# A change to a kernel

A Trainium2 kernel in raw Bass. Each change is traced through the code before it is run; then its result is given, and at the end why.

## The inputs

From the reference program:

~~~python
D_MODEL = 2048
BATCH = 1
SEQ = 256
DEPTH = 1
N_MIXERS = 3
N_HEADS = 16
HEAD_DIM = D_MODEL // N_HEADS
D_FF = 4 * D_MODEL
CONV_WIDTH = 31
MOBA_BLOCK = 256
MOBA_TOPK = 3
MOBA_Q_CHUNK = 16
FOX_Q_BLOCK = 128
NORM_EPS = 1e-6
NEG_INF = -1e30
LAYER_MIXERS = tuple(i % N_MIXERS for i in range(DEPTH))
N_CONV = LAYER_MIXERS.count(0)
N_MOBA = LAYER_MIXERS.count(1)
N_FOX = LAYER_MIXERS.count(2)
HEAD_DIM_2 = 128
N_HEADS_A = D_MODEL // 256
N_KV_A = max(1, N_HEADS_A // 4)
N_HEADS_B = D_MODEL // 256
GRID_W = 64
NA_ROWS = 8
NA_COLS = 16
Q_BLOCK = 128
ROPE_THETA = 10000.0
ROPE_AXIS_DIM = HEAD_DIM_2 // 2
D_FF_2 = -(-(8 * D_MODEL) // (3 * 256)) * 256
IN_SPLITS = (
    N_HEADS_A * HEAD_DIM_2,
    N_KV_A * HEAD_DIM_2,
    N_KV_A * HEAD_DIM_2,
    N_HEADS_B * HEAD_DIM_2,
    N_HEADS_B * HEAD_DIM_2,
    N_HEADS_B * HEAD_DIM_2,
    D_MODEL,
    D_MODEL,
)
D_IN = sum(IN_SPLITS)
_drawn_inputs = setup_inputs
def setup_inputs(seed=0):
    out = dict(first_inputs(seed))
    for name, value in second_inputs(seed + 1).items():
        if name != "x":
            out[name + "_2"] = value
    return out
def setup_inputs(seed=0):
    import zlib
    import numpy as np
    out = dict(_drawn_inputs(seed))
    spreads = {}
    factors = {'norm1_g': 4.596,
     'norm2_g': 3.33,
     'conv_b_in': 4.764,
     'conv_ln_g': 4.229,
     'conv_ln_b': 4.739,
     'conv_b_out': 2.927,
     'b_ada_2': 5.749,
     'norm1_w_2': 8.0,
     'q_norm_w_2': 8.0,
     'k_norm_w_2': 8.0,
     'nat_rpb_2': 51.242,
     'norm2_w_2': 6.909,
     'conv_dw_b': 3.667}
    for name, (base, spread) in spreads.items():
        noise = np.random.default_rng([zlib.crc32(name.encode()), seed]).standard_normal(out[name].shape)
        drawn = base * np.exp(spread * noise) if base else spread * noise
        out[name] = jnp.asarray(drawn.astype(out[name].dtype))
    for name, factor in factors.items():
        out[name] = (out[name] * factor).astype(out[name].dtype)
    return out
~~~

## The kernel

This version passes the check below. Parts that the changes do not touch are left out, as marked.

~~~python
from collections import deque
from contextlib import ExitStack
import numpy as np
import concourse.bass as bass
from concourse import mybir
F32 = mybir.dt.float32
F32R = mybir.dt.float32r
ALU = mybir.AluOpType
ACT = mybir.ActivationFunctionType
AX = mybir.AxisListType
D = 2048
S = 256
NKT = D // 128
TAPS = 31
PAD = TAPS - 1
EPS = 1e-6
SCALE = 128.0 ** -0.5
NSTAGE = 6
NPAIR = 3
NSCR = 7
# ... lines 21 to 42 left out
class Engine:
    def __init__(self, api, sem):
        self.api, self.sem, self.n, self.queue, self.waited = api, sem, 0, [], {}
    def wait(self, *after):
        need = {}
        for sem, value in after:
            if value > need.get(id(sem), (sem, 0))[1]:
                need[id(sem)] = (sem, value)
        for key, (sem, value) in need.items():
            if value > self.waited.get(key, 0):
                self.waited[key] = value
                self.queue.append((self.api.wait_ge, (sem, value), {}, None, 0))
    def put(self, fn, *args, after=(), signal=True, **kw):
        self.wait(*after)
        if signal:
            self.n += 1
        self.queue.append((fn, args, kw, self.sem if signal else None, 1))
        return (self.sem, self.n)
    def load(self, out, src, line, after=()):
        self.wait(*after)
        line[1] += 16
        self.queue.append((self.api.dma_start, (out, src), {}, line[0], 16))
        return (line[0], line[1])
    def run(self):
        for fn, args, kw, sem, k in self.queue:
            made = fn(*args, **kw)
            if sem is not None:
                made.then_inc(sem, k)
class Ring:
    def __init__(self, bufs):
        self.bufs, self.freed, self.i = bufs, [[] for _ in bufs], 0
    def take(self):
        n = len(self.bufs)
        i = next(k % n for k in range(self.i, self.i + n) if self.freed[k % n] is not None)
        self.i = i + 1
        after, self.freed[i] = self.freed[i], None
        return i, self.bufs[i], list(after)
    def any_free(self):
        return any(f is not None for f in self.freed)
    def n_free(self):
        return sum(f is not None for f in self.freed)
    def give(self, i, *tokens):
        self.freed[i] = list(tokens)
def build_program(nc, a, out):
    ctx = ExitStack()
    with ctx:
        def sb(name, shape, dt=F32):
            return ctx.enter_context(nc.sbuf_tensor(name, shape, dt))
        def sem(name):
            return ctx.enter_context(nc.semaphore(name))
        stage = sb("stage", [128, NSTAGE, 2, 512])
        with nc.sbuf_tensor("stage2", [128, NFIRST - NSTAGE, 2, 512], F32) as stage2:
            pass
        whi = sb("whi", [128, NPAIR, 2, 512], F32R)
        wlo = sb("wlo", [128, NPAIR, 2, 512], F32R)
        X = sb("X", [128, 2, D])
        with nc.sbuf_tensor("hx", [128, 2 * NKT, S], F32) as hx:
            pass
        hhi = sb("hhi", [128, NKT, S], F32R)
        hlo = sb("hlo", [128, NKT, S], F32R)
        R3 = sb("R3", [128, 2, 2, D])
        G = sb("G", [128, 2, D])
# ... lines 105 to 110 stand in the diff
        PB = sb("PB", [128, 112])
        PC = sb("PC", [128, 112])
        rope = sb("rope", [128, 2, 2, 64])
        qkw = sb("qkw", [128, 2, 128])
        CS = sb("CS", [128, 2, NKT])
        MC = sb("MC", [128, 4, 2, NKT])
        ST = sb("ST", [128, 64])
        with nc.sbuf_tensor("DW", [128, 4, 124], F32) as DW:
            pass
        mask = sb("mask", [128, 2, S])
        with nc.sbuf_tensor("R2f", [128, 9216], F32) as R2f:
            pass
        with nc.sbuf_tensor("uhi", [128, NKT, S], F32R) as uhi:
            with nc.sbuf_tensor("ulo", [128, NKT, S], F32R) as ulo:
                pass
        banks = [ctx.enter_context(nc.psum_tensor(f"bank{i}", [128, 512], F32)) for i in range(8)]
        T = Engine(nc.tensor, sem("s_pe"))
        V = Engine(nc.vector, sem("s_dve"))
        A = Engine(nc.scalar, sem("s_act"))
        P = Engine(nc.gpsimd, sem("s_pool"))
        Y = Engine(nc.sync, sem("s_sp"))
# ... lines 132 to 138 left out
        misc = Ring(banks[6:8])
        tiles = Ring([scr[:, i, :] for i in range(NSCR)])
# ... lines 141 to 144 left out
        t = P.put(nc.gpsimd.memset, ident[:, :], 0.0)
        P.put(nc.gpsimd.memset, ones[:, :], 1.0)
        P.put(nc.gpsimd.memset, ST[:, 60:61], EPS)
# ... lines 148 to 150 left out
        consts = P.put(nc.gpsimd.affine_select, out=ident[:, :], in_=ident[:, :], compare_op=ALU.not_equal,
                       fill=1.0, base=0, pattern=[[-1, 128]], channel_multiplier=1, after=[t])
        eps = ST[:, 60:61]
        raw = {}
        def rows(name, src, at, n, key):
# ... lines 156 to 158 left out
            buf, ln, _ = raw[key]
            raw[key][2] = (Y if key == "Z" else P).load(buf[at:at + n, 0:128], src, ln)
# ... lines 161 to 191 left out
        def param_columns(key, dst, n):
            buf, _, loaded = raw[key]
# ... lines 194 to 198 left out
        buf, _, loaded = raw["Z"]
        b, bank, free = misc.take()
# ... lines 201 to 204 left out
        tasks, slow = deque(), deque()
# ... lines 206 to 223 left out
        def later(n, task):
            delayed.append((tile_no[0] + n, task))
# ... lines 226 to 271 left out
        def start_loads():
            while loaded_upto[0] < len(stream) and earlier_in_slot(loaded_upto[0]) < consumed[0]:
# ... lines 274 to 277 left out
                src = stream[i]["src"]
# ... lines 279 to 289 left out
        def consume():
# ... lines 291 to 298 left out
            elif it["kind"] == "w":
# ... lines 300 to 303 left out
                hi = A.put(nc.scalar.activation, whi[:, j, :, :], slots[s], ACT.Copy,
                           after=[landed] + free)
                E, api = (P, nc.gpsimd) if it["pool"] else (V, nc.vector)
                lo = E.put(api.tensor_tensor, wlo[:, j, :, :], slots[s],
# ... lines 308 to 310 left out
            else:
# ... lines 312 to 326 left out
                        m["last"] = V.put(nc.vector.tensor_scalar, m["buf"][1], w, c, None, ALU.mult,
                                          after=[landed, m["cond"]] + m["buf"][2])
                    else:
                        m["last"] = V.put(nc.vector.scalar_tensor_tensor, out=m["buf"][1], in0=w, scalar=c,
                                          in1=m["buf"][1], op0=ALU.mult, op1=ALU.add, after=[landed, m["last"]])
                    stage_free[s] = [m["last"]]
                if kt == 15:
                    if m.get("wait"):
# ... lines 335 to 343 left out
        mod_cols = {}
# ... lines 345 to 356 left out
            m["last"] = P.put(nc.gpsimd.tensor_tensor, m["buf"][1], m["buf"][1], buf, ALU.add,
                              after=[t, m["last"]])
# ... lines 359 to 367 left out
                m["last"] = T.put(nc.tensor.matmul, groups[m["group"]][j][0:1, :], c, w[:, j * 512:(j + 1) * 512],
                                  start=(kt == 0), stop=(kt == N_MOD_PE - 1), signal=(j == 1),
                                  after=[landed, m["cond"]] + m["free"])
# ... lines 371 to 373 left out
                m["last"] = V.put(nc.vector.scalar_tensor_tensor, out=m["buf"][1], in0=w, scalar=c,
                                  in1=m["buf"][1], op0=ALU.mult, op1=ALU.add, after=[landed, m["last"]])
# ... lines 376 to 383 left out
                m["last"] = V.put(nc.vector.tensor_tensor, row, row, groups[m["group"]][j][0:1, :], ALU.add,
                                  after=[t, rows])
            group_free[m["group"]] = [m["last"]]
        def mod_columns(m, bank, t):
            block, k, q = m["block"], m["norm"], m["q"]
            n = 2 * block + k
            sc, sh = (MC[:, n, j, 4 * q:4 * q + 4] for j in range(2))
            bias = [biases[block][:, 48 * k + 16 * j + 4 * q:48 * k + 16 * j + 4 * q + 4] for j in range(2)]
# ... lines 392 to 399 left out
        def mod_end(m):
# ... lines 401 to 403 left out
            block = m["block"]
            i, buf, _ = m["buf"]
            made = m["last"]
            def finish(last, task):
# ... lines 408 to 412 left out
                if m["aside"]:
                    later(2, whole)
                else:
                    whole()
            if not m["pair"]:
                which, half = m["chunk"] // 2, m["chunk"] % 2
                for q in range(2 * half, 2 * half + 2):
                    b, bank, free = misc.take()
                    t = T.put(nc.tensor.matmul, bank[:, :], ones[:, :], buf[:, (q % 2) * 512:(q % 2) * 512 + 512],
                              start=True, stop=True, after=[made, consts] + free)
                    def add(q=q, b=b, bank=bank, t=t):
                        g = G[:, which // 3, q * 512:(q + 1) * 512]
                        gate_chunk[(block, which, q)] = V.put(
                            nc.vector.scalar_tensor_tensor, out=g, in0=bank[:, :], scalar=1.0 - block, in1=g,
                            op0=ALU.add, op1=ALU.add, after=[t, gate_bias[(block, which)]])
                        misc.give(b, gate_chunk[(block, which, q)])
                    finish(q % 2, add)
            else:
                b, bank, free = misc.take()
                for j in range(8):
                    t = T.put(nc.tensor.matmul, bank[:, j:j + 1], buf[:, j * 128:(j + 1) * 128], ones[:, 0:1],
                              start=True, stop=True, after=[made, consts] + free)
                finish(True, lambda: misc.give(b, mod_columns(m, bank, t)))
            m["ring"].give(i, t)
        def gate_bias_load(block, which, after):
            name = ("mod_b", "b_ada_2")[block]
            gate_bias[(block, which)] = Y.load(
                G[:, which // 3, :], a[name][:, which * D:(which + 1) * D].to_broadcast([128, D]),
                line(f"s_gb{block}{which}"), after=after)
        sumsq = {}
        def square_sum(tok, q, after):
            i, buf, free = tiles.take()
            t = A.put(nc.scalar.activation, buf, X[:, tok, q * 512:(q + 1) * 512], ACT.Square,
                      accum_out=ST[:, tok * 4 + q:tok * 4 + q + 1], after=[after] + free + list(sumsq.get("read", [])))
            tiles.give(i, t)
            sumsq[(tok, q)] = t
        def rstd_of_sums():
            t = [V.put(nc.vector.tensor_reduce, ST[:, 8 + tok:9 + tok], ST[:, 4 * tok:4 * tok + 4], AX.X, ALU.add,
                       after=[sumsq[(tok, q)] for q in range(4)]) for tok in range(2)]
            sumsq["read"] = t
            t = [A.put(nc.scalar.activation, ST[:, 10 + tok:11 + tok], ST[:, 8 + tok:9 + tok], ACT.Sqrt, bias=eps,
                       scale=1.0 / D, after=[t[tok], consts]) for tok in range(2)]
            return [V.put(nc.vector.reciprocal, ST[:, 12 + tok:13 + tok], ST[:, 10 + tok:11 + tok],
                          after=[t[tok]]) for tok in range(2)]
        def split(hi_out, lo_out, exact, after, free, rounded=None):
            if rounded is None:
                hi = A.put(nc.scalar.activation, hi_out, exact, ACT.Copy, after=list(after) + free)
            else:
                hi = rounded()
# ... lines 462 to 468 stand in the diff
                i, buf, free = tiles.take()
                t = V.put(nc.vector.tensor_scalar, buf, X[:, tok, q * 512:(q + 1) * 512],
                          ST[:, 12 + tok:13 + tok], None, ALU.mult, after=[rstd[tok]] + free)
# ... lines 472 to 489 stand in the diff
                kt = 4 * q + 2 * half
# ... lines 491 to 509 stand in the diff
        def x_quarter(q):
            scaled = scale_rows(q, first["rstd"])
            for half in range(2):
                b, bank, free = misc.take()
                for k in range(2):
                    for tok in range(2):
                        kk = 2 * half + k
                        t = T.put(nc.tensor.transpose, bank[:, k * 256 + tok * 128:k * 256 + tok * 128 + 128],
                                  scaled[tok][1][:, kk * 128:(kk + 1) * 128], ident[:, :],
                                  after=[scaled[tok][2], consts] + free)
                kt = 4 * q + 2 * half
                x_columns[kt] = A.put(nc.scalar.activation, hx[:, kt:kt + 2, :],
                                      bank[:, :].rearrange("p (k n) -> p k n", k=2), ACT.Copy, after=[t])
                misc.give(b, x_columns[kt])
            for i, _, _ in scaled:
                tiles.give(i, t)
        def modulate_quarter(q):
            cols = [mod_cols[(0, 0, q)], mod_cols[(0, 1, q)]]
            for kt in range(4 * q, 4 * q + 4):
                h, after = hx[:, kt, :], cols + [x_columns[kt - kt % 2]]
                if kt % 2:
                    t = A.put(nc.scalar.activation, h, h, ACT.Identity, scale=MC[:, 0, 0, kt:kt + 1],
                              bias=MC[:, 0, 1, kt:kt + 1], after=after)
                else:
                    t = V.put(nc.vector.tensor_scalar, h, h, MC[:, 0, 0, kt:kt + 1], MC[:, 0, 1, kt:kt + 1],
                              ALU.mult, ALU.add, after=after)
                h_ready[kt] = [t]
        pe_list = []
        def chunk(w, col, row0, nkt, lhs, ready, epilogue, pool=False, kt0=0, third=False):
            c = dict(w=w, col=col, row0=row0, nkt=nkt, lhs=lhs, ready=ready, epilogue=epilogue, kt0=kt0, pool=pool, third=third)
            return [dict(c=c, t=t, kind="w", pool=bool(pool) and t % pool == pool - 1,
                         src=w[row0 + 256 * t:row0 + 256 * (t + 1), col:col + 512]) for t in range(nkt // 2)]
        def mod_pairs(block, norm, q, aside=False, soon=False, then=None):
            w = a[("mod_w", "w_ada_2")[block]][0].rearrange("r (w n) -> r w n", w=6)
            m = dict(block=block, norm=norm, q=q, pair=True, cond=(cond, cond2)[block], aside=aside, soon=soon)
            if then is not None:
                m["then"] = then
            return [dict(kind="m", mod=m, t=t, src=w[128 * t:128 * (t + 1), 3 * norm:3 * norm + 2, 512 * q:512 * (q + 1)])
                    for t in range(NKT)]
        def gate_tiles(block, which, half, aside=False, then=None, wait=False):
            w = a[("mod_w", "w_ada_2")[block]][0]
            ch = 2 * which + half
            m = dict(block=block, chunk=ch, pair=False, cond=(cond, cond2)[block], aside=aside, soon=False, wait=wait)
            if then is not None:
                m["then"] = then
            return [dict(kind="m", mod=m, t=t, src=w[128 * t:128 * (t + 1), ch * 1024:(ch + 1) * 1024])
                    for t in range(NKT)]
        def mix(main, extra):
            o, n = [], 0
            for i, it in enumerate(main):
                o.append(it)
                want = (i + 1) * len(extra) // len(main)
                o += extra[n:want]
                n = want
            return o
        n_chunk = [0]
        def pe_tile(g):
# ... lines 567 to 585 left out
            hi, lo = c["lhs"]
# ... lines 587 to 590 left out
            done = {}
            for n, (k, tok) in enumerate(order):
# ... lines 593 to 596 left out
                first, last = kt == 0, kt == c["nkt"] - 1
# ... lines 598 to 626 left out
        def conv_in_chunk(p, third=False):
            c = dict(w=w_ci, nkt=NKT, lhs=(hx, hx), ready=h_ready, epilogue=conv_in_epilogue(p), kt0=0,
                     third=third, done_tiles={})
            src = w_ci.rearrange("(t p) (h n) -> p t h n", p=128, h=2)
            return [dict(c=c, t=t, kind="n", packed=True,
                         src=src[:, 2 * t:2 * t + 2, :, 256 * p:256 * (p + 1)]) for t in range(NKT // 2)]
        def to_lhs(src_bufs, kt0, dst, ready, free_lhs):
            hi_t, lo_t = dst
            for half in range(2):
                b, bank, free = misc.take()
                for k in range(2):
                    for tok in range(2):
                        kk = 2 * half + k
                        _, buf, made = src_bufs[tok]
# ... lines 641 to 643 left out
                hi, lo = split(hi_t[:, kt:kt + 2, :], lo_t[:, kt:kt + 2, :],
# ... lines 645 to 654 left out
        for tok in range(2):
# ... lines 656 to 670 left out
        def tap_dve(ct, j, out, first, after):
            if first:
                bias = PA[:, 48 + ct:49 + ct] if j == 0 else 0.0
# ... lines 674 to 677 left out
        def dve_job(cts):
# ... lines 679 to 689 left out
            def end_late():
                b, bank, _ = job["bank"]
# ... lines 692 to 703 left out
            def end_early():
                b, bank, _ = job["bank"]
# ... lines 706 to 725 left out
        def diags_ahead(ct, lo, hi_, read=()):
# ... lines 727 to 729 left out
        def pe_job(ct):
            job = {}
            def part(lo, hi_):
# ... lines 733 to 740 left out
                def end():
                    if ct < LN_EARLY:
                        conv_done[ct] = A.put(nc.scalar.activation, CV[:, ct, :], bank[:, 0:S], ACT.Identity,
                                              bias=PA[:, 48 + ct:49 + ct], after=[t, params["A"]])
# ... lines 745 to 770 left out
        def evacuate(pair, done, func=ACT.Copy):
# ... lines 772 to 776 left out
        def conv_in_epilogue(p):
            def start(pair, done, free_group):
                def first():
# ... lines 780 to 782 left out
                    def turn():
# ... lines 784 to 786 left out
                        two = state["two"] = [misc.take(), misc.take()]
                        for gate in (1, 0):
                            _, bank, free = two[gate]
                            for k in range(2):
                                for tok in range(2):
                                    kk = 2 * gate + k
                                    _, buf, made = got[tok]
# ... lines 794 to 806 left out
                    def sigmoids():
                        two = state["two"]
                        gates_in = state["gates"]
                        state["sig"] = i, sig, free = tiles.take()
                        for k in range(2):
                            ct = 2 * p + k
                            state["sigmoid"] = A.put(nc.scalar.activation, sig[:, k * S:(k + 1) * S],
                                                     two[1][1][:, k * S:(k + 1) * S], ACT.Sigmoid,
                                                     bias=PA[:, 32 + ct:33 + ct],
                                                     after=[gates_in, params["A"]] + free)
                        misc.give(two[1][0], state["sigmoid"])
                    def gated():
                        b, bank, _ = state["two"][0]
                        i, sig, _ = state["sig"]
# ... lines 821 to 839 left out
        def ln_square(n, t):
# ... lines 841 to 847 left out
            first, last = count == 1, count == ln["of_squares"]
# ... lines 849 to 899 left out
        def layer_norm():
# ... lines 901 to 906 left out
            t = V.put(nc.vector.scalar_tensor_tensor, out=va[:, 0:S], in0=ln["squares"][1][:, 0:S], scalar=1.0 / D,
                      in1=va[:, 0:S], op0=ALU.mult, op1=ALU.subtract, after=[t, ln["spread"]])
            misc.give(ln["sums"][0], shift)
            misc.give(ln["squares"][0], t)
            t = A.put(nc.scalar.activation, va[:, S:2 * S], va[:, 0:S], ACT.Sqrt, bias=eps, scale=1.0, after=[t])
            A.put(nc.scalar.activation, ST[:, 62:63], eps, ACT.Silu, after=[consts])
# ... lines 913 to 915 left out
            def shifted(ct):
                cv = CV[:, ct:ct + 2, :]
                ln["shifted", ct] = V.put(nc.vector.tensor_tensor, cv, cv, shifts, ALU.subtract,
                                          after=[shift, ln["d", ct], ln["d", ct + 1], ln["total"]])
            shifted(0)
            r = V.put(nc.vector.reciprocal, va[:, 0:S], va[:, S:2 * S], after=[t])
            def scale(ct):
                cv = CV[:, ct:ct + 2, :]
                ln["scaled", ct] = V.put(nc.vector.tensor_tensor, cv, cv, factors, ALU.mult,
                                         after=[r, ln["shifted", ct]])
                if ct == NKT - 2:
                    tiles.give(im, ln["scaled", ct])
                    tiles.give(iv, ln["scaled", ct])
            def finish(ct):
                if ct + 2 < NKT:
                    shifted(ct + 2)
                    scale(ct + 2)
                i, buf, free = tiles.take()
                for k in range(2):
                    e = A.put(nc.scalar.activation, buf[:, k * S:(k + 1) * S], CV[:, ct + k, :], ACT.Silu,
                              scale=PA[:, 64 + ct + k:65 + ct + k], bias=PA[:, 80 + ct + k:81 + ct + k],
                              after=[ln["scaled", ct]] + free)
                s_ready[ct] = s_ready[ct + 1] = split(hhi[:, ct:ct + 2, :], hlo[:, ct:ct + 2, :],
                                                      buf.rearrange("p (k n) -> p k n", k=2), [e],
                                                      [conv_in_read[0], conv_done[PE_JOBS[1]]])
                tiles.give(i, s_ready[ct][1])
            scale(0)
            for ct in pairs:
                tasks.append(lambda ct=ct: finish(ct))
        x_ready = {}
        def residual_epilogue(q, block, which, last=True):
            def start(pair, done, free_group):
                def first():
                    freed = []
                    for tok in range(2):
                        i, buf, free = tiles.take()
                        after = [done[tok]] + free
                        src = pair[tok][:, :]
                        t = V.put(nc.vector.tensor_tensor, buf, src, G[:, which // 3, q * 512:(q + 1) * 512], ALU.mult,
                                  after=after + [gate_chunk[(block, which, q)]])
                        freed.append(t)
                        xs = X[:, tok, q * 512:(q + 1) * 512]
# ... lines 958 to 965 stand in the diff
        x_free = [[]]
        def add_output_bias(half):
            for q in (2 * half, 2 * half + 1):
                i, buf, free = tiles.take()
                t = P.put(nc.gpsimd.tensor_tensor, buf, bout[:, q * 512:(q + 1) * 512],
                          G[:, 0, q * 512:(q + 1) * 512], ALU.mult, after=[gate_chunk[(0, 2, q)]] + bout_in + free)
                for tok in range(2):
                    xs = X[:, tok, q * 512:(q + 1) * 512]
                    t2 = P.put(nc.gpsimd.tensor_tensor, xs, xs, buf, ALU.add, after=[t, h_scaled[(q, tok)]])
                tiles.give(i, t2)
                x_free[0] = [t2]
        conv_in_read = [None]
        seq = []
        w_ci = a["conv_w_in"][0]
        ci = [conv_in_chunk(p, third=(p == 0)) for p in range(8)]
        def modulated(q):
            tasks.append(lambda: modulate_quarter(q))
            if q > 1:
                tasks.append(lambda: diags_ahead(PE_JOBS[0], 16 * (q - 2), min(16 * q - 16, TAPS)))
        early = [mod_pairs(0, 0, q, soon=True, then=lambda q=q: modulated(q)) for q in range(4)]
        seq += early[0]
        for q in range(3):
            seq += mix([it for c in ci[0:3] for it in c[2 * q:2 * q + 2]], early[q + 1])
# ... lines 989 to 991 left out
        mods = mod_pairs(0, 1, 0, aside=True)
        for half in range(2):
            mods += gate_tiles(0, 2, half, aside=True, then=lambda half=half: at_tail.append(lambda: add_output_bias(half)))
        for q in range(1, 3):
            mods += mod_pairs(0, 1, q, aside=True)
        seq += mix(rest[:-8], mods[:N_MOD_IN - 5]) + mix(rest[-8:], mods[N_MOD_IN - 5:N_MOD_IN])
        n_conv_in = n_native = 64
        n_first[0] = len(seq)
        co = []
        for q in range(4):
            co += chunk(a["conv_w_out"][0], q * 512, 0, NKT, (hhi, hlo), s_ready,
                        residual_epilogue(q, 0, 2))
        last = mod_pairs(0, 1, 3, aside="PE")
        some = mods[N_MOD_IN:N_MOD_IN + N_MOD_TAIL]
        tail = last[0:2] + some[0:3] + [last[2], some[3], last[3], some[4]] + last[4:N_MOD_PE]
        seq += tail + co[:3] + mix(co[3:N_MOD_OUT], last[N_MOD_PE:] + mods[N_MOD_IN + N_MOD_TAIL:]) + co[N_MOD_OUT:]
        n_tail = n_first[0] = n_first[0] + len(tail)
        h2_ready, marks = {}, {}
        mlp = []
        def part_epilogue(make, kt0, ready, key):
            def start(pair, done, free_group):
                def first():
                    bufs = make(pair, done, free_group)
                    if bufs is not None:
                        later(L_LHS, lambda: to_lhs(bufs, kt0, (uhi, ulo), ready, [marks[key]] if key else []))
                tasks.append(first)
            return start
        def relu_squared(pair, done, free_group):
            got = evacuate(pair, done, ACT.Relu)
            free_group(got[0][2], got[1][2])
            return [(i, buf, V.put(nc.vector.tensor_tensor, buf, buf, buf, ALU.mult, after=[t]))
                    for i, buf, t in got]
        u_parts = []
        for p in range(4):
            ready = {}
            u_parts.append(ready)
            key = ("w2", p - 1) if p else "convread"
            for c in range(4):
                mlp += chunk(a["mlp_w1"][0], (4 * p + c) * 512, 0, NKT, (hhi, hlo), h2_ready,
                             part_epilogue(relu_squared, 4 * c, ready, key), pool=3)
            for q in range(4):
                mlp += chunk(a["mlp_w2"][0], q * 512, p * D, NKT, (uhi, ulo), ready,
                             residual_epilogue(q, 0, 5, last=(p == 3)), pool=3)
            mlp[-1]["mark"] = ("w2", p)
        mods = gate_tiles(0, 5, 0) + gate_tiles(0, 5, 1)
# ... lines 1037 to 1043 stand in the diff
        head_ready = {}
        w_in = a["w_in_2"][0]
        def rotate(tok, dst, src, after, free):
            n = src.shape[1]
            sv = src.rearrange("p h (d e) -> p h d e", e=2)
            dv = dst.rearrange("p h (d e) -> p h d e", e=2)
            cos = rope[:, 0:1, tok, :].to_broadcast([128, n, 64])
            sin = rope[:, 1:2, tok, :].to_broadcast([128, n, 64])
            i, tmp, free_t = tiles.take()
            tv = tmp[:, 0:n * 64].rearrange("p (h d) -> p h d", h=n)
            t2v = tmp[:, 256:256 + n * 64].rearrange("p (h d) -> p h d", h=n)
            tt = nc.vector.tensor_tensor
            t1 = V.put(tt, dv[:, :, :, 0], sv[:, :, :, 0], cos, ALU.mult, after=after + free)
            t2 = V.put(tt, tv, sv[:, :, :, 1], sin, ALU.mult, after=after + free_t)
            t3 = V.put(tt, dv[:, :, :, 1], sv[:, :, :, 0], sin, ALU.mult, after=after + free)
            t4 = V.put(tt, t2v, sv[:, :, :, 1], cos, ALU.mult, after=after + free_t)
            V.put(tt, dv[:, :, :, 0], dv[:, :, :, 0], tv, ALU.subtract, after=[t1, t2])
            t6 = V.put(tt, dv[:, :, :, 1], dv[:, :, :, 1], t2v, ALU.add, after=[t3, t4])
            tiles.give(i, t6)
            return t6
        def head_norm(got, n, which):
            state = {}
            def views(tok):
                _, buf, _ = got[tok]
                st = [ST[:, 16 + 12 * tok + 4 * k:16 + 12 * tok + 4 * k + n] for k in range(3)]
# ... lines 1069 to 1071 left out
            def squares(tok):
                j, sq, free = tiles.take()
                state[tok] = [j, sq, None]
                h3, s3, st = views(tok)
                t = V.put(nc.vector.tensor_tensor, s3, h3, h3, ALU.mult, after=[got[tok][2]] + free)
                state[tok][2] = V.put(nc.vector.tensor_reduce, st[0], s3, AX.X, ALU.add, after=[t])
            def roots():
                for tok in range(2):
                    _, _, st = views(tok)
                    state[tok][2] = A.put(nc.scalar.activation, st[1], st[0], ACT.Sqrt, bias=eps, scale=1.0 / 128,
                                          after=[state[tok][2], consts])
            def scale(tok):
                h3, s3, st = views(tok)
                t = V.put(nc.vector.reciprocal, st[2], st[1], after=[state[tok][2]])
                for h in range(n):
                    t2 = V.put(nc.vector.scalar_tensor_tensor, out=s3[:, h, :], in0=h3[:, h, :],
                               scalar=st[2][:, h:h + 1], in1=qkw[:, which, :], op0=ALU.mult, op1=ALU.mult,
# ... lines 1089 to 1102 left out
        def heads_to_slots(got, n, dst0):
            for half in range((n + 1) // 2):
                b, bank, free = misc.take()
                for k in range(2):
                    for tok in range(2):
                        kk = 2 * half + k
                        _, buf, made = got[tok]
# ... lines 1110 to 1123 left out
        def proj_epilogue(ci):
            def start(pair, done, free_group):
                def first():
# ... lines 1127 to 1134 left out
                    if ci < 3:
                        n, which = (4, 0) if ci < 2 else (2, 1)
# ... lines 1137 to 1169 left out
        def load_biases():
            after = [marks[("w2", 3)], marks["gates_read"]]
            ln_b = line("s_rpb")
            for h in range(8):
                for rq in range(4):
                    dst = bias_of(h)[64 * (rq % 2):64 * (rq % 2) + 64, rq // 2, :].rearrange("p (r c) -> p r c", r=4)
                    src = bass.AP(a["nat_rpb_2"].tensor, h * 465 + (7 - rq) * 31 + 15 - 63, [[1, 64], [31, 4], [1, 64]])
# ... lines 1177 to 1190 left out
        def att_scores(h):
# ... lines 1192 to 1202 left out
            if h < 8:
                src, made, scale = bank3, t, SCALE
                t = V.put(nc.vector.tensor_reduce, mx, src, AX.X, ALU.max, after=[made] + old)
            else:
                p3 = p.rearrange("p (t n) -> p t n", t=2)
                made = V.put(nc.vector.scalar_tensor_tensor, out=p3, in0=bank3, scalar=SCALE, in1=bias_of(h - 8),
                             op0=ALU.mult, op1=ALU.add, after=[t, bias_ready[h - 8]] + free_p)
                src, scale = p3, 1.0
# ... lines 1211 to 1213 left out
            for qt in range(2):
                e = A.put(nc.scalar.activation, p3[:, qt, :], src[:, qt, :], ACT.Exp, bias=ng[:, qt:qt + 1],
                          scale=scale, accum_out=sm[:, qt:qt + 1], after=[t, made] + free_p + old)
# ... lines 1217 to 1223 left out
        def att_turn(h):
            j, p3, made = att[h]["p"]
# ... lines 1226 to 1235 left out
        def att_values(h):
            j, pt, made = att[h]["pt"]
# ... lines 1238 to 1263 left out
        seq += proj[:-28] + mix(proj[-28:], gate_tiles(1, 2, 0, wait=True))
# ... lines 1265 to 1282 left out
        def merge_b(q):
            def start(pair, done, free_group):
                def first():
                    got, bufs = [], []
                    for tok in range(2):
                        s = R3[:, 1, tok, q * 512:(q + 1) * 512]
                        m = R3[:, 0, tok, q * 512:(q + 1) * 512]
                        t = V.put(nc.vector.tensor_tensor, s, pair[tok][:, :], s, ALU.mult,
                                  after=[done[tok], sg_ready[(1, tok, q)]])
                        got.append(t)
                        t = V.put(nc.vector.tensor_tensor, m, m, s, ALU.add, after=[t, sg_ready[("m", tok, q)]])
                        bufs.append((None, m, t))
                    free_group(*got)
                    later(L_LHS, lambda: to_lhs(bufs, 4 * q, (uhi, ulo), m_ready, [marks["slots_read"][0], marks["slots_read"][1]]))
                tasks.append(first)
            return start
        oab = []
        for q in range(4):
            oab += chunk(a["w_oa_2"][0], q * 512, 0, 8, (hhi, hlo), yk_ready, merge_a(q))
            oab += chunk(a["w_ob_2"][0], q * 512, 0, 8, (hhi, hlo), yk_ready, merge_b(q), kt0=8)
# ... lines 1303 to 1306 left out
        seq += oab[:8] + mix(oab[8:], gate_tiles(1, 2, 1)) + wo
        h4_ready = {}
        def silu_gate(pair, done, free_group):
            marks["silu"] = evacuate(pair, done, ACT.Silu)
            free_group(*[t for _, _, t in marks["silu"]])
        def times_up(pair, done, free_group):
            o = []
            for tok, (i, buf, t) in enumerate(marks["silu"]):
                o.append((i, buf, V.put(nc.vector.tensor_tensor, buf, pair[tok][:, :], buf, ALU.mult,
                                        after=[done[tok], t])))
            free_group(*[t for _, _, t in o])
            return o
        ffn = []
        c0 = 0
        for p, n in enumerate((4, 4, 3)):
            ready = {}
            key = ("down", p - 1) if p else "wo"
            for c in range(n):
                ffn += chunk(a["w_ffn_gate_2"][0], (c0 + c) * 512, 0, NKT, (hhi, hlo), h4_ready,
                             part_epilogue(silu_gate, 0, ready, None))
                ffn += chunk(a["w_ffn_up_2"][0], (c0 + c) * 512, 0, NKT, (hhi, hlo), h4_ready,
                             part_epilogue(times_up, 4 * c, ready, key))
            for q in range(4):
                ffn += chunk(a["w_ffn_down_2"][0], q * 512, c0 * 512, 4 * n, (uhi, ulo), ready,
                             residual_epilogue(q, 1, 5, last=(p == 2)))
            ffn[-1]["mark"] = ("down", p)
            c0 += n
# ... lines 1334 to 1340 stand in the diff
        n2 = n1 + len(co)
        n3 = n2 + len(mlp)
        n4 = n3 + len(proj)
        n5 = n4 + len(oab) + len(wo)
        n6 = n5 + len(ffn)
        assert n6 == len(pe_list)
        def load_x():
            x_in.append(Y.load(X[:, :, :], a["x"][0].rearrange("(t p) n -> p t n", p=128), line("s_x")))
        def load_gates():
            gate_bias_load(0, 2, [])
            gate_bias_load(0, 5, [])
            bout_in.append(Y.load(bout, a["conv_b_out"].to_broadcast([128, D]), line("s_bout")))
        beside[6] = load_x
        beside[90] = load_gates
        start_loads()
        def products(lo, hi_):
            for g in range(lo, hi_):
                pe_tile(g)
                if "mark" in pe_list[g]:
                    marks[pe_list[g]["mark"]] = pe_done[-1]
                if g == hi_ - 6 and lo:
                    warm = A.put(nc.scalar.activation, ST[:, 61:62], eps, ACT.Sqrt, after=[consts])
# ... lines 1363 to 1373 stand in the diff
            run_one()
        products_of.freed[2] = list(params.values()) + [cond]
        products(0, n1)
        conv_in_read[0] = pe_done[-1]
        def tail_item():
            if consumed[0] < n_tail:
                consume()
        assert not halves
        while tasks:
            tasks.popleft()()
            if len(tasks) == 3:
                break
        tail_item()
        tail_item()
        while misc.n_free() < 2:
            run_one()
        while tasks:
# ... lines 1391 to 1403 left out
        while tasks or delayed:
# ... lines 1405 to 1413 left out
        while tasks or delayed:
# ... lines 1415 to 1417 left out
        A.put(nc.scalar.activation, ST[:, 61:62], eps, ACT.Sqrt, after=[consts])
# ... lines 1419 to 1429 left out
        marks["R3_free"] = [marks["bout_read"]] + accs.freed[1] + accs2.freed[0] + accs2.freed[1] + \
            products_of.freed[0] + products_of.freed[1] + products_of.freed[2]
        del accs.bufs[1:], accs.freed[1:]
        load_biases()
        products(n3, n4)
        flush()
        split_y()
        marks["slots_read"] = yk_ready[15]
        gate_bias_load(1, 2, [att[("st", 15)][0]])
        gate_bias_load(1, 5, [att[("st", 15)][0]])
        for task in ends_waiting:
            later(4, task)
        products(n4, n5)
        norm_phase(3, h4_ready, pe_done[-1])
        fw = R3[:, 0, 0, :]
        fw_in = Y.load(fw, a["final_w_2"].rearrange("(a n) -> a n", a=1).to_broadcast([128, D]), line("s_fw"),
# ... lines 1446 to 1460 stand in the diff
        def _(e):
            Y.run()
        @block.gpsimd
        def _(e):
            P.run()
        @block.scalar
        def _(e):
            A.run()
        @block.vector
        def _(e):
            V.run()
        @block.tensor
        def _(e):
            T.run()
def shape_constants():
# ... lines 1476 to 1484 left out
def kernel(**inputs):
# ... lines 1486 to 1495 left out
    for name, v in given.items():
        arrays[f"in_{name}"] = v
        args[name] = nc.dram_tensor(f"in_{name}", v.shape, _mybir.dt.from_np(v.dtype), kind="ExternalInput").ap()
    out = nc.dram_tensor("out_0", (1, S, D), F32, kind="ExternalOutput").ap()
# ... lines 1500 to 1502 left out
~~~

## The check

Each version is built for the chip and then run in the instruction-level simulator with its race detector on. The run must end, and the outputs must be finite and agree with the reference within bounds. A version can fail by a data race, a semaphore race, a deadlock, NaN or inf, wrong values, a read of memory that it has not written, or a refusal by the build. The simulator fills memory that was never written with NaN and refuses most reads of bytes that still belong to an earlier tile. The race detector takes semaphore waits and drains, with what follows from them, as order. Queue order serves between TensorE's matmuls and transposes, except in the row-tile case below; on another engine it does not order a compute instruction's write after an earlier compute instruction's read, whatever the distance. It also counts as data races, when nothing orders them, two engines on one PSUM bank and 32-partition quadrant, reads included; two matmuls from different row tiles of one tiling mode into one bank and quadrant; and two Pool instructions in which different Q7 cores both read or both write the same 16 partitions, the cores being counted from each operand's start partition. A wait on an engine's compute instruction covers its earlier compute instructions. Most reads of SBUF or PSUM bytes last written under another tensor's name are refused, padding included.

## Change 1, to the kernel above

~~~diff
--- before.py
+++ after.py
@@ -105,6 +105,7 @@
         scr = sb("scr", [128, NSCR, 512])
         acc = sb("acc", [128, 1024])
         ident = sb("ident", [128, 128])
+        dg = sb("dg", [128, 2, 128])
         ones = sb("ones", [128, 128])
         flip = sb("flip", [128, 128])
         PA = sb("PA", [128, 112])
@@ -462,7 +463,21 @@
             lo = V.put(nc.vector.tensor_tensor, lo_out, exact, hi_out.bitcast(F32), ALU.subtract,
                        after=list(after) + [hi] + free)
             return hi, lo
-        h_scaled, scaled_rows = {}, {}
+        h_scaled, partial, std = {}, {}, {}
+        dg_read = []
+        def partial_sums():
+            for tok in range(2):
+                t = V.put(nc.vector.tensor_reduce, ST[:, 8 + tok:9 + tok], ST[:, 4 * tok:4 * tok + 3], AX.X, ALU.add,
+                          after=[sumsq[(tok, q)] for q in range(3)])
+                partial[tok] = V.put(nc.vector.tensor_scalar, ST[:, 14 + tok:15 + tok], ST[:, 8 + tok:9 + tok],
+                                     1.0 / D, EPS, ALU.mult, ALU.add, after=[t] + list(sumsq.get("read", [])))
+        def root_of(tok):
+            std[tok] = A.put(nc.scalar.activation, ST[:, 10 + tok:11 + tok], ST[:, 4 * tok + 3:4 * tok + 4], ACT.Sqrt,
+                             bias=ST[:, 14 + tok:15 + tok], scale=1.0 / D, after=[sumsq[(tok, 3)], partial[tok]])
+            if tok:
+                sumsq["read"] = [partial[0], partial[1], std[0], std[1]]
+        def rstd_of(tok):
+            return V.put(nc.vector.reciprocal, ST[:, 12 + tok:13 + tok], ST[:, 10 + tok:11 + tok], after=[std[tok]])
         def scale_rows(q, rstd):
             scaled = []
             for tok in range(2):
@@ -472,18 +487,48 @@
                 scaled.append((i, buf, t))
                 h_scaled[(q, tok)] = t
             return scaled
-        def norm_quarter(n, q, rstd, ready, free_lhs):
-            scaled = scaled_rows.pop((n, q), None) or scale_rows(q, rstd)
+        turned = {}
+        def turn_quarter(q, made):
+            if misc.n_free() < 2:
+                later(1, lambda: turn_quarter(q, made))
+                return
+            two = [misc.take(), misc.take()]
+            t = {}
+            for tok in range(2):
+                for kk in range(4):
+                    _, bank, free = two[kk % 2]
+                    o = (kk // 2) * 256 + tok * 128
+                    xs = X[:, tok, (4 * q + kk) * 128:(4 * q + kk + 1) * 128]
+                    t[kk] = T.put(nc.tensor.matmul, bank[:, o:o + 128], xs, dg[:, tok, :], start=True, stop=True,
+                                  after=[made[tok]] + free)
+            dg_read[:] = [t[3]]
+            turned[q] = two, t
+        def modulate_first(n, ready, free_lhs):
+            two, t = turned.pop(0)
+            cols = [mod_cols[(n, 0, 0)], mod_cols[(n, 1, 0)]]
+            for half in range(2):
+                i, buf, free = tiles.take()
+                exact, hi = {}, {}
+                for kk in (2 * half, 2 * half + 1):
+                    src = two[kk % 2][1][:, half * 256:half * 256 + 256]
+                    sc, sh = MC[:, n, 0, kk:kk + 1], MC[:, n, 1, kk:kk + 1]
+                    exact[kk] = V.put(nc.vector.tensor_scalar, buf[:, (kk % 2) * 256:(kk % 2) * 256 + 256], src, sc, sh,
+                                      ALU.mult, ALU.add, after=[t[kk]] + cols + free)
+                    hi[kk] = A.put(nc.scalar.activation, hhi[:, kk, :], src, ACT.Identity, scale=sc, bias=sh,
+                                   after=[t[kk]] + cols + free_lhs)
+                for kk in (2 * half, 2 * half + 1):
+                    lo = V.put(nc.vector.tensor_tensor, hlo[:, kk, :], buf[:, (kk % 2) * 256:(kk % 2) * 256 + 256],
+                               hhi[:, kk, :].bitcast(F32), ALU.subtract, after=[exact[kk], hi[kk]] + free_lhs)
+                    ready[kk] = (hi[kk], lo)
+                tiles.give(i, lo)
+            for k in range(2):
+                misc.give(two[k][0], exact[2 + k], hi[2 + k])
+        def modulate_turned(n, q, ready, free_lhs):
+            if q not in turned:
+                later(1, lambda: modulate_turned(n, q, ready, free_lhs))
+                return
+            two, t = turned.pop(q)
             cols = [mod_cols[(n, 0, q)], mod_cols[(n, 1, q)]]
-            two = [misc.take(), misc.take()]
-            for kk in range(4):
-                _, bank, free = two[kk % 2]
-                for tok in range(2):
-                    o = (kk // 2) * 256 + tok * 128
-                    t = T.put(nc.tensor.transpose, bank[:, o:o + 128], scaled[tok][1][:, kk * 128:(kk + 1) * 128],
-                              ident[:, :], after=[scaled[tok][2], consts] + free)
-            for i, _, _ in scaled:
-                tiles.give(i, t)
             e0, bufs = [], []
             for half in range(2):
                 bufs.append(tiles.take())
@@ -491,19 +536,17 @@
                 e0.append(V.put(nc.vector.tensor_scalar, bufs[half][1][:, 0:256],
                                 two[0][1][:, half * 256:half * 256 + 256],
                                 MC[:, n, 0, kt:kt + 1], MC[:, n, 1, kt:kt + 1], ALU.mult, ALU.add,
-                                after=[t] + cols + bufs[half][2]))
+                                after=[t[2 * half]] + cols + bufs[half][2]))
             for half in range(2):
                 i, buf, free = bufs[half]
                 kt = 4 * q + 2 * half
                 e1 = A.put(nc.scalar.activation, buf[:, 256:512], two[1][1][:, half * 256:half * 256 + 256],
                            ACT.Identity, scale=MC[:, n, 0, kt + 1:kt + 2], bias=MC[:, n, 1, kt + 1:kt + 2],
-                           after=[t] + cols + free)
+                           after=[t[2 * half + 1]] + cols + free)
                 hi, lo = split(hhi[:, kt:kt + 2, :], hlo[:, kt:kt + 2, :], buf.rearrange("p (k n) -> p k n", k=2),
                                [e0[half], e1], free_lhs)
                 tiles.give(i, lo)
                 ready[kt] = ready[kt + 1] = (hi, lo)
-                if half == 0 and n > 0 and q < 3:
-                    scaled_rows[(n, q + 1)] = scale_rows(q + 1, rstd)
             misc.give(two[0][0], e0[1])
             misc.give(two[1][0], e1)
         x_columns = {}
@@ -958,8 +1001,15 @@
                         t = V.put(nc.vector.tensor_tensor, xs, xs, buf, ALU.add, after=[t] + x_free[0])
                         tiles.give(i, t)
                         x_ready[(tok, q)] = t
-                        if last:
+                        if last and q == 3:
+                            square_sum(tok, q, t)
+                            root_of(tok)
+                        elif last:
                             later(1, lambda tok=tok, t=t: square_sum(tok, q, t))
+                            if which == 5 and block == 1:
+                                later(2, lambda tok=tok: times_final(tok, q))
+                    if last and q == 2:
+                        later(3, partial_sums)
                     free_group(*freed)
                 tasks.append(first)
             return start
@@ -1037,7 +1087,7 @@
         for n in range(2):
             for q in range(4):
                 mods += mod_pairs(1, n, q)
-        seq += mix(mlp, mods)
+        seq += mlp[:6] + mix(mlp[6:50], mods[:32]) + mix(mlp[50:-6], mods[32:]) + mlp[-6:]
         h3_ready = {}
         slot = R2f[:, :].rearrange("p (h n) -> p h n", h=36)
         QA, KA, QB, KB, VA, VB = 0, 8, 10, 18, 26, 28
@@ -1334,7 +1384,7 @@
         mods = []
         for half in range(2):
             mods += gate_tiles(1, 5, half)
-        seq += mix(ffn[:64], mods) + ffn[64:]
+        seq += ffn[:8] + mix(ffn[8:72], mods) + ffn[72:]
         stream += seq
         pe_list += [it for it in seq if it["kind"] != "m"]
         n1 = n_conv_in
@@ -1363,11 +1413,25 @@
                 between_tiles()
         def norm_phase(n, ready, lhs_read):
             flush()
-            r = rstd_of_sums()
+            made = []
+            for tok in range(2):
+                r = rstd_of(tok)
+                made.append(V.put(nc.vector.tensor_scalar, dg[:, tok, :], ident[:, :], ST[:, 12 + tok:13 + tok], None,
+                                  ALU.mult, after=[r, consts] + dg_read))
             while any((n, k, q) not in mod_cols for k in range(2) for q in range(4)):
                 run_one() if tasks or delayed or slow else consume()
-            for q in range(4):
-                tasks.append(lambda q=q: norm_quarter(n, q, r, ready, [lhs_read]))
+            turn_quarter(0, made)
+            modulate_first(n, ready, [lhs_read])
+            turn_quarter(1, made)
+            later(1, lambda: modulate_turned(n, 1, ready, [lhs_read]))
+            for q in (2, 3):
+                later(2 * q - 2, lambda q=q: turn_quarter(q, made))
+                later(2 * q - 1, lambda q=q: modulate_turned(n, q, ready, [lhs_read]))
+        final = {}
+        def times_final(tok, q):
+            xs = X[:, tok, q * 512:(q + 1) * 512]
+            final[(tok, q)] = V.put(nc.vector.tensor_tensor, xs, xs, fw[:, q * 512:(q + 1) * 512], ALU.mult,
+                                    after=[sumsq[(tok, q)], fw_in])
         while consumed[0] < 14:
             consume()
         while tasks:
@@ -1446,15 +1510,28 @@
                        after=[pe_done[-1]])
         products(n5, n6)
         flush()
-        r = rstd_of_sums()
         out_line = line("s_out")
         ov = out[0].rearrange("(t p) n -> t p n", p=128)
+        r = [rstd_of(tok) for tok in range(2)]
+        made = {}
         for tok in range(2):
-            for q in range(4):
+            rstd = ST[:, 12 + tok:13 + tok]
+            for q in (3, 2):
                 xs = X[:, tok, q * 512:(q + 1) * 512]
-                t = V.put(nc.vector.scalar_tensor_tensor, out=xs, in0=xs, scalar=ST[:, 12 + tok:13 + tok],
-                          in1=fw[:, q * 512:(q + 1) * 512], op0=ALU.mult, op1=ALU.mult, after=[r[tok], fw_in, sumsq[(tok, q)]])
-                done = Y.load(ov[tok, :, q * 512:(q + 1) * 512], xs, out_line, after=[t])
+                if q == 3:
+                    made[tok, q] = V.put(nc.vector.scalar_tensor_tensor, out=xs, in0=xs, scalar=rstd,
+                                         in1=fw[:, q * 512:(q + 1) * 512], op0=ALU.mult, op1=ALU.mult,
+                                         after=[r[tok], fw_in, sumsq[(tok, q)]])
+                else:
+                    made[tok, q] = V.put(nc.vector.tensor_scalar, xs, xs, rstd, None, ALU.mult,
+                                         after=[r[tok], final[(tok, q)]])
+            for q in (0, 1):
+                xs = X[:, tok, q * 512:(q + 1) * 512]
+                made[tok, q] = A.put(nc.scalar.activation, xs, xs, ACT.Copy, scale=rstd,
+                                     after=[r[tok], final[(tok, q)]])
+            for q in (0, 3, 1, 2):
+                done = Y.load(ov[tok, :, q * 512:(q + 1) * 512], X[:, tok, q * 512:(q + 1) * 512], out_line,
+                              after=[made[tok, q]])
         Y.wait(done)
         block = ctx.enter_context(nc.Block())
         @block.sync
~~~

### Trace

1. Hunks in diff order.
 - `dg = sb("dg", [128, 2, 128])`: new SBUF tensor, 1024 B per partition.
 - `partial_sums`, `root_of`, `rstd_of`: three-quarter sums on V, square root on A, reciprocal on V; ST columns 0-15.
 - `turn_quarter`: PE matmuls of X slices against `dg` into two `misc` banks.
 - `modulate_first`: reads those banks from V and A, writes `hhi`, `hlo` for kt 0-3.
 - `modulate_turned`: replaces `norm_quarter`; evictions wait on `t[2 * half]` and `t[2 * half + 1]` in place of the last transpose.
 - Residual epilogue: q=3 squares at once, q<3 later, plus `times_final` and `partial_sums`.
 - `seq` for `mlp` and `ffn`: modulation tiles move away from both ends of `mlp` and from the start of `ffn`.
 - `norm_phase`: builds `dg`, runs quarters 0 and 1 directly, 2 and 3 by `later`.
 - Output stage: V scales q=3 and q=2, A scales q=0 and q=1, stores in the order 0, 3, 1, 2.

2. Space. Bytes per partition:
 - stage 24576, whi and wlo 24576, X 16384: 65536.
 - hhi and hlo 32768, R3 32768, G 16384: 147456.
 - scr 14336, acc 4096: 165888.
 - ident, ones, flip 1536, PA/PB/PC 1344: 168768.
 - rope and qkw 2048, CS 128, MC 512, ST 256: 171712.
 - mask 2048, R2f overlay 36864: 210624.
 - With dg: 211648, against about 208 KiB, the usable size the Trainium skill's SBUF page gives. `stage2`, `hx` and `DW` are overlays of sizes already counted. It fits by about 1,200 B on the printed allocations.

3. Is the new matmul right? `out = lhsT.T @ rhs` gives out[m, n] = sum over k of X[k, m] * dg[k, n]. With dg diagonal this is X[n, m] * rstd[n], the scaled transpose. Operands are F32 in SBUF, and the output is 128 F32 columns in PSUM. Each has `start=True` and disjoint columns, so cleared bits hurt nothing. `dg` is written whole on V from `ident` after `consts`, and PE waits on `made[tok]`. That V token also covers the earlier V adds into X.

4. Are the ST columns ordered between rounds? `square_sum` waits on `sumsq["read"]`, which becomes `[partial[0], partial[1], std[0], std[1]]` in `root_of(1)`. ST 8+tok is rewritten by V only after A's new squares, which waited for the old `partial`. ST 10+tok is rewritten by A after `partial[tok]`, a V instruction later than the old reciprocal. ST 12+tok is rewritten after `std[tok]`, hence after the previous V readers. ST 14+tok is rewritten after the old `std`. Among printed uses this closes.

5. Can `dg` or X be overwritten under PE reads? `dg_read[:] = [t[3]]` holds the last PE matmul of the last turned quarter, and the next `dg` write waits on it. X is next written by a residual epilogue whose first V instruction waits on `done[tok]`, a later PE matmul. The PE completes in order. Closed.

6. Bank contents in `turn_quarter(0, made)`. The loop is tok outer, kk inner, with `two[kk % 2]` and `o = (kk // 2) * 256 + tok * 128`.
 - tok 0: kk 0 to first bank columns 0-127; kk 1 to second bank 0-127; kk 2 to first bank 256-383; kk 3 to second bank 256-383.
 - tok 1: kk 0 to first bank 128-255; kk 1 to second bank 128-255; kk 2 to first bank 384-511; kk 3 to second bank 384-511.
 - With PE count c before: tokens end at t[0]=c+5, t[1]=c+6, t[2]=c+7, t[3]=c+8.

7. Does a reader of the first bank wait for all PE writes into it? In `modulate_first`, half 0, kk 0:
 `exact[kk] = V.put(... src, sc, sh, ALU.mult, ALU.add, after=[t[kk]] + cols + free)`.
 The wait is PE ≥ c+5. The write c+7 goes to columns 384-511 of the same bank, on all 128 partitions. `cols` are older V tokens and `free` belongs to the scratch tile; neither names c+7. Nothing makes PE's c+7 wait for V's read either, since its waits are only `made[tok]` and the bank's old frees. So a V read and a PE write of one bank and quadrant are unordered.

8. Do the two readers exclude each other? For the same kk,
 `hi[kk] = A.put(nc.scalar.activation, hhi[:, kk, :], src, ACT.Identity, ... after=[t[kk]] + cols + free_lhs)`
 reads the identical `src` as `exact[kk]`. Neither lists the other's token; `free_lhs` is the earlier PE read of `hhi`. The first cross wait is in `lo`, after `[exact[kk], hi[kk]]`, which comes after both reads have been issued. For kk 0, V and A both read the first bank once PE reaches c+5; for kk 1 both read the second. The Trainium skill's PSUM page says ScalarE-read with VectorE-read of one bank and quadrant is a collision, on the same bytes included. The detector counts this pair too.

9. Could an earlier wait on the queues hide it? Before these, V holds the `dg` writes; A holds `root_of(1)` and any warm-up activation. Neither engine waits there for the other's bank read, which is issued later. In half 1, `exact[2]` and `hi[2]` follow `lo` on V. `lo` orders V behind A's hi[0] and hi[1] only, and the pair on kk 2 is again unordered. Nothing closes it.

10. `modulate_turned`, quarter 1: V reads only the first bank and A only the second, so they do not meet. `e0[0]` waits t[0], while PE's kk 2 of tok 1 still writes the first bank; `e1` of half 0 waits t[1] while kk 3 writes the second. When this task is delayed a tile the writes have probably landed, but no wait says so. The removed code waited for the last transpose.

11. Remaining places. `times_final` rewrites X after `sumsq[(tok, q)]` and `fw_in`. The output copies wait on `r[tok]` and `final`, and the eight stores reach 128 on `s_out` before `Y.wait(done)`. `mlp[:6]` and `ffn[:8]` put no modulation tiles first, and a modulation end needs 16 items, so none meets the `misc` banks held by the deferred quarters. The bodies of `flush` and `run_one` are left out. No build refusal follows from the printed lines.

12. Weighing: the V/A read pair in `modulate_first` is unordered on every schedule and is reached at the first `norm_phase`, together with the PE write against V read of step 7. It precedes any wrong value. The forecast is a PSUM bank conflict reported as a data race.

Verdict before the run: it fails with a data race (chance of passing: 3 in 100).

### Result

The version failed with a data race.

~~~text
PsumBankConflict: PSUM bank conflict (core 0): DVE READ(bank6) and the earlier PE WRITE(bank6) both use PSUM bank 6, partitions 0-31, and nothing orders them: the earlier instruction is PE instruction #929 and engine DVE is only synchronized with PE instructions through #927.
Prior Instruction I-13455 :  PE Matmult out=[dt.float32@bank6_set+384:[[512, 128], [1, 128]]] in=[dt.float32@dg_set+128:[[256, 128], [1, 128]], dt.float32@X_set+2304:[[4096, 128], [1, 128]]] start_tensor_calc=True stop_tensor_calc=True tile_size=(128, 128) tile_position=(0, 0)  update:S[s_pe]++1
Current Instruction I-7950 : DVE TensorScalarPtr wait:S[s_pe]>=387 out=[dt.float32@scr_set+512:[[3584, 128], [1, 256]]] in=[dt.float32@bank6_set:[[512, 128], [1, 256]], dt.float32@MC_set+32:[[128, 128], [1, 1]], dt.float32@MC_set+48:[[128, 128], [1, 1]]] op0=AluOpType.mult reverse0=False op1=AluOpType.add reverse1=False apply_transpose=False is_tensor_scalar_addr=False is_scalar_tensor_tensor=False is_tensor_tensor_scan=False negate_second_output=False  update:S[s_dve]++1
~~~

## Trying a fix

Step 7 found this. PE #929, `dg_set+128` by `X_set+2304` into `bank6_set+384`, is its write c+7 (tok 1, kk 2); the DVE's `s_pe`>=387 is t[0], reaching #927. Steps 8 to 10 name the unordered V/A reads and the same early waits in `modulate_turned`; all need mending.

~~~diff
--- before.py
+++ after.py
@@ -514,7 +514,7 @@
                     sc, sh = MC[:, n, 0, kk:kk + 1], MC[:, n, 1, kk:kk + 1]
                     exact[kk] = V.put(nc.vector.tensor_scalar, buf[:, (kk % 2) * 256:(kk % 2) * 256 + 256], src, sc, sh,
-                                      ALU.mult, ALU.add, after=[t[kk]] + cols + free)
+                                      ALU.mult, ALU.add, after=[t[2 + kk % 2]] + cols + free)
                     hi[kk] = A.put(nc.scalar.activation, hhi[:, kk, :], src, ACT.Identity, scale=sc, bias=sh,
-                                   after=[t[kk]] + cols + free_lhs)
+                                   after=[t[2 + kk % 2], exact[kk]] + cols + free_lhs)
                 for kk in (2 * half, 2 * half + 1):
                     lo = V.put(nc.vector.tensor_tensor, hlo[:, kk, :], buf[:, (kk % 2) * 256:(kk % 2) * 256 + 256],
@@ -537,5 +537,5 @@
                                 two[0][1][:, half * 256:half * 256 + 256],
                                 MC[:, n, 0, kt:kt + 1], MC[:, n, 1, kt:kt + 1], ALU.mult, ALU.add,
-                                after=[t[2 * half]] + cols + bufs[half][2]))
+                                after=[t[2]] + cols + bufs[half][2]))
             for half in range(2):
                 i, buf, free = bufs[half]
@@ -543,5 +543,5 @@
                 e1 = A.put(nc.scalar.activation, buf[:, 256:512], two[1][1][:, half * 256:half * 256 + 256],
                            ACT.Identity, scale=MC[:, n, 0, kt + 1:kt + 2], bias=MC[:, n, 1, kt + 1:kt + 2],
-                           after=[t[2 * half + 1]] + cols + free)
+                           after=[t[3]] + cols + free)
                 hi, lo = split(hhi[:, kt:kt + 2, :], hlo[:, kt:kt + 2, :], buf.rearrange("p (k n) -> p k n", k=2),
                                [e0[half], e1], free_lhs)
~~~

t[2] and t[3] are the last writes into the first and second bank, so every read follows them. A reads each slice after V; `lo` makes V wait for both A reads before half 1, so the V/A pairs are ordered both ways. In `modulate_turned` each bank has one reader. The waits form no cycle and take no space. The remaining risk is a later fault that the first report hid, in the ST columns, the output stage or left-out code. Chance of passing: 85 in 100.

The patched version passed the check.

The run confirms that these waits clear the reported conflict and that the check finds no other fault in the patched version; that version was not run on a chip. The patch cures the fault by real order. It gives up the overlap of V and A on one slice, and the start of the half-0 reads before their bank's last matmul. The A edge of step 8 and the two waits in `modulate_turned` were not tested alone.

## Why change 1 failed

The check's rule is one bank and 32-partition quadrant, so disjoint columns do not separate a reader from the matmuls that still fill its bank, and two reading engines need an order too. The old `norm_quarter` waited on the last transpose, a single `t`, and gave V one bank and A the other.

On a chip, the Trainium skill's PSUM page says a TensorE write meeting a VectorE read in one bank and quadrant raises `PSUM_COLLISION`, at disjoint columns too, and readers mostly get wrong data. The missing wait permits that overlap; whether it occurs in time is not run.

The trace in hindsight. The forecast was right, and steps 7, 8 and 10 hold. Step 12 put the V and A read pair of step 8 first; the message names the PE write and V read of step 7, and leaves the V and A pair unreported. Two remarks are inexact, and neither bears on the verdict: step 1 has quarter 1 run directly, but only its `turn_quarter` is, while its `modulate_turned` goes through `later(1, ...)`; and step 9 has `hi[2]` follow `lo` on V, but `hi[2]` is on A and waits for no `lo`, so only `exact[2]` follows it. Step 7's "older V tokens" for `cols` rested on left-out lines; the message confirms only that they did not synchronize DVE with the later write. The failing run already shows that the build did not refuse the kernel, which agrees with step 2. The stores and task placement of step 11 were tested by the patched version, which passed with them unchanged.

To carry over. When one wait on the last PE write is replaced by per-slice tokens, check for each PSUM bank and quadrant that every matmul into it is covered by a wait at or before the reader on its engine, or stands on PE at or behind a wait for that read. Check also that no second engine reads or writes that bank and quadrant unordered.
